# A change to a kernel

A Trainium2 kernel in raw Bass. Each change is traced through the code before it is run; then its result is given, and at the end why.

## The inputs

From the reference program:

~~~python
D_MODEL = 1024
BATCH = 1
SEQ = 512
DEPTH = 2
GRID_W = 64
N_HEADS = 16
N_KV_HEADS = 4
HEAD_DIM = D_MODEL // N_HEADS
GROUP = N_HEADS // N_KV_HEADS
Q_BLOCK = 128
ROPE_THETA = 10000.0
ATTN_QKV = N_HEADS * HEAD_DIM + 2 * N_KV_HEADS * HEAD_DIM
GLA_HEADS = 4
GLA_DK = D_MODEL // 2 // GLA_HEADS
GLA_DV = D_MODEL // GLA_HEADS
GLA_QK = GLA_HEADS * GLA_DK
GLA_V = GLA_HEADS * GLA_DV
GATE_RANK = 16
GATE_TAU = 16.0
GLA_CHUNK = 64
GLA_IN = 2 * GLA_QK + 2 * GLA_V + 2 * GATE_RANK
D_FF = 4 * D_MODEL
N_MIXERS = 2
N_ATTN = (DEPTH + 1) // 2
N_GLA = DEPTH // 2
EPS = 1e-6
DEPTH_2 = 1
CHUNK = 64
HEAD_DIM_2 = 64
A_HEADS = 4
A_LEFT_CHUNKS = 8
A_MAX_REL = 128
B_HEADS = 4
C_HEADS = 4
IDX_HEADS = 4
IDX_DIM = 64
TOPK_MAX = 256
N_BRANCH = 3
MIX_W = 256
D_FF_2 = 2816
CONV_W = 3
NEG = -1e30
N_IN = sum(COL_SIZES)
_drawn_inputs = setup_inputs
def setup_inputs(seed=0):
    out = dict(first_inputs(seed))
    for name, value in second_inputs(seed + 1).items():
        if name != "x":
            out[name + "_2"] = value
    return out
def setup_inputs(seed=0):
    import zlib
    import numpy as np
    out = dict(_drawn_inputs(seed))
    spreads = {}
    factors = {'attn_q_norm': 5.477,
     'attn_k_norm': 5.869,
     'b_ada_2': 2.711,
     'b_gate_2': 27.701,
     'rel_table_2': 4.588,
     'conv_b_2': 8.0,
     'gla_b_gate': 2.755}
    for name, (base, spread) in spreads.items():
        noise = np.random.default_rng([zlib.crc32(name.encode()), seed]).standard_normal(out[name].shape)
        drawn = base * np.exp(spread * noise) if base else spread * noise
        out[name] = __import__('jax').numpy.asarray(drawn.astype(out[name].dtype))
    for name, factor in factors.items():
        out[name] = (out[name] * factor).astype(out[name].dtype)
    return out
~~~

## The kernel

This version passes the check below. Parts that the changes do not touch are left out, as marked.

~~~python
from contextlib import ExitStack
import numpy as np
import concourse.bass as bass
import concourse.mybir as mybir
F32 = mybir.dt.float32
F32R = mybir.dt.float32r
ALU = mybir.AluOpType
ACT = mybir.ActivationFunctionType
AX = mybir.AxisListType.X
P = 128
S = 512
D = 1024
KT = D // P
TT = S // P
# ... lines 15 to 17 left out
HD = 64
D_FF = 4096
MLP_UNITS = D_FF // 256
# ... lines 21 to 23 left out
CH = 64
# ... lines 25 to 29 left out
N_QKV, N_PROJ, N_MLP, N_GLA, N_MIX = 6, 4, 2 * MLP_UNITS, 13, 26
N_FFN = 3 * FFN_UNITS
B_QKV = 0
B_WO0 = B_QKV + N_QKV
# ... lines 34 to 44 left out
PRM = {}
# ... lines 46 to 52 left out
IDENT, HALVES, ROT_A, ROT_B, CAUSAL, ADMIT = (P * i for i in range(6))
RESET = 6 * P
N_CON = RESET + S
def build(nc, xT_d, wb_d, ada_d, prm_d, con_d, rope_d, gup_d, rel_d, sel_d, out_d):
    with ExitStack() as ctx:
        def sb(name, shape, dt=F32, scope=ctx):
            return scope.enter_context(nc.sbuf_tensor(name, shape, dt))
        def sem(name):
            return ctx.enter_context(nc.semaphore(name))
# ... lines 62 to 84 left out
        ps = ctx.enter_context(nc.psum_tensor("ps", [P, 8, S], F32))
        trow = sq[:].rearrange("p a (b s) -> p (a b) s", s=S)
        def pc(name, i=0, n=1):
            return prm[:, PRM[name] + i:PRM[name] + i + n]
        cact = pc("c", 0, KT)
        def mat(at):
            return con[:, at:at + P]
        def scoped(specs):
            with ExitStack() as scope:
                return {n: sb(n, s, d, scope) for n, s, d in specs}
        with ExitStack() as scope:
            at_ = {n: sb(n, s, d, scope) for n, s, d in [
                ("a_q2", [P, 16, S], F32R), ("a_kh", [P, 4, S], F32R), ("a_kl", [P, 4, S], F32R),
# ... lines 98 to 107 stand in the diff
            ("m_xhi", [P, KT, S], F32R), ("m_xlo", [P, KT, S], F32R)])
        with ExitStack() as scope:
            gl = {n: sb(n, s, F32, scope) for n, s in [
                ("g_q", [P, 2, GLA_H, S]), ("g_k", [P, 2, GLA_H, S]), ("g_v", [P, TT, D]), ("g_r", [P, KT, S]),
                ("g_a", [P, 2, TT, P]), ("g_dec", [P, 2, GLA_H, NCH]), ("g_tot", [P, GLA_H, NCH]), ("g_dec2", [P, 2, GLA_H, TT])]}
            with ExitStack() as s2:
                gl.update({n: sb(n, s, F32, s2) for n, s in [
                    ("g_x", [P, GLA_H, S]), ("g_t", [P, GLA_H, S]), ("g_z", [32, S]), ("g_up", [32, 2, S])]})
            with ExitStack() as s2:
                gl.update({n: sb(n, s, F32, s2) for n, s in [
                    ("g_s", [P, 2, TT, GLA_DV]), ("g_kd", [P, 2, S]), ("g_kt", [P, 2, TT, P])]})
        with ExitStack() as scope:
            mx = {n: sb(n, s, d, scope) for n, s, d in [("x_yhi", [P, 6, S], F32R)]}
            with ExitStack() as s2:
                mx.update({n: sb(n, s, F32, s2) for n, s in [("x_pad", [P, 2, S]), ("x_braw", [P, 4, 256])]})
# ... lines 123 to 148 left out
        x_in = [sem(f"x_in{c}") for c in range(4)]
        prm_in, con_in, rope_in, rope2_in, gup_in = map(sem, ("prm_in", "con_in", "rope_in", "rope2_in", "gup_in"))
        ones_set, ident_set = sem("ones_set"), sem("ident_set")
        w_in = [sem("w_in0"), sem("w_in1")]
        hi_done, split_done = sem("hi_done"), sem("split_done")
        block_done = sem("block_done")
        n_sq, n_ssq, n_std, n_fold = sem("n_sq"), sem("n_ssq"), sem("n_std"), sem("n_folded")
        n_row, n_hi, n_app, n_gained = sem("n_row"), sem("n_hi"), sem("n_app"), sem("n_gained")
        chain = sem("dve_chain")
        achain = sem("act_chain")
        out_st = sem("out_st")
        links = {"d": 0, "a": 0}
        def link(dve, ins):
            links["d"] += 1
            ins.then_inc(chain, 1)
            dve.wait_ge(chain, links["d"])
        def alink(act, ins):
            links["a"] += 1
            ins.then_inc(achain, 1)
            act.wait_ge(achain, links["a"])
        def split_hi(act, b, slot):
            act.wait_ge(w_in[slot], _land(b, slot))
            if not (isinstance(b, int) and b < 2):
                act.wait_ge(block_done, b - 1)
            act.activation(w_hi[:, slot], w_raw[:, slot], ACT.Copy).then_inc(hi_done, 1)
        def _land(b, slot):
            return 16 * (b // 2 + 1) if isinstance(b, int) else (b - slot) * 8 + 16
        def split_lo(dve, b, slot):
            dve.wait_ge(hi_done, b + 1)
            dve.tensor_tensor(w_lo[:, slot], w_raw[:, slot], w_hi[:, slot].bitcast(F32), ALU.subtract).then_inc(split_done, 1)
        def quarter_hi(act, b, slot, i):
            if i == 0:
                act.wait_ge(w_in[slot], _land(b, slot))
                act.wait_ge(block_done, b - 1)
# ... lines 183 to 186 left out
        def quarter_lo(dve, b, slot, i):
            if i == 0:
                dve.wait_ge(hi_done, b + 1)
            w = slice(512 * i, 512 * i + 512)
            ins = dve.tensor_tensor(w_lo[:, slot, w], w_raw[:, slot, w], w_hi[:, slot, w].bitcast(F32), ALU.subtract)
            if i == 3:
                ins.then_inc(split_done, 1)
        def next_hi(act, b, slot):
            if not (isinstance(b, int) and b >= N_BLOCKS):
                split_hi(act, b, slot)
# ... lines 197 to 205 left out
        def pe_block(pe, b, slot, hh, pair, rows=None, ntiles=2, each=None, tiles=range(KT)):
            pe.wait_ge(split_done, b + 1)
            for k in tiles:
                if rows is not None:
                    pe.wait_ge(n_app, rows + k + 1)
                if each is not None:
                    each(k)
                for n in range(ntiles):
                    last = three(pe, ps[:, 2 * pair + n, :], wtile(slot, k * 256 + n * P),
                                 (hh[0][:, k, :], hh[1][:, k, :]), k == 0, k == KT - 1)
            return last.then_inc(block_done, 1) if KT - 1 in tiles else last
        def pe_token_block(pe, b, slot, pair, width=256, count=True, after=None):
            pe.wait_ge(split_done, b + 1)
            for t in range(TT):
                out = ps[:, 2 * pair + t // 2, (t % 2) * 256:(t % 2) * 256 + width]
                for k in range(KT):
                    rows = slice(t * P, (t + 1) * P)
                    w = slice(k * 256, k * 256 + width)
                    pe.matmul(out, h_hi[:, k, rows], w_hi[:, slot, w], start=k == 0, stop=False)
                    pe.matmul(out, h_lo[:, k, rows], w_hi[:, slot, w], start=False, stop=False)
                    last = pe.matmul(out, h_hi[:, k, rows], w_lo[:, slot, w], start=False, stop=k == KT - 1)
                if after is not None and t < TT - 1:
                    after(t)
            return last.then_inc(block_done, 1) if count else last
        two = lambda ap: ap.rearrange("p (a s) -> p a s", a=2)
        def pair_(i):
            return ps[:, 2 * i:2 * i + 2, :]
        HH = (h_hi, h_lo)
        def squares(n):
            return {5: mx["x_sq"], 7: ff["f_c"]}.get(n, sq)
        G_ROOT, G_BOTH = con[:, IDENT + 80:IDENT + 88], con[:, IDENT + 88:IDENT + 96]
# ... lines 237 to 243 left out
        n_half = sem("n_half")
        def third_square(n):
            return (ff["f_r"][:, 1] if n == 8 else ml["m_r"][:, 0]).rearrange("p (a s) -> p a s", a=2)
        def act_square(act, n, j, src):
            if n in APART and j >= 2:
                if j == 3:
                    act.wait_ge(n_fold, 2 * FOLDED.index(n) + 1)
                to = third_square(n) if j == 2 else two(sq[:, 1])
                for i in range(2):
                    scale = G_ROOT[:, 2 * j + i:2 * j + i + 1] if n == 4 else 1.0
# ... lines 254 to 266 left out
            to = squares(n)[:, square_slot(n, j)].rearrange("p (a s) -> p a s", a=2)
# ... lines 268 to 288 left out
        def pool_fold(pool, n):
            for j in (1,) if n in APART else (1, 2):
# ... lines 291 to 293 left out
                pool.tensor_tensor(squares(n)[:, 0], squares(n)[:, 0], squares(n)[:, 1], ALU.add).then_inc(n_fold, 1)
        def dve_fold(dve, n):
            dve.wait_ge(n_sq, 4 * n + 3)
            dve.wait_ge(n_fold, 2 * FOLDED.index(n) + 1)
            dve.tensor_tensor(two(sq[:, 0]), two(sq[:, 0]), third_square(n), ALU.add).then_inc(n_fold, 1)
        def act_std(act, n, bank):
            act.wait_ge(n_ssq, ssq_before(n + 1))
            to = X_R4[:] if n == 5 else rstd[:]
            alink(act, act.activation(to, ps[:, bank, :], ACT.Ln, bias=EPS2 if n == 4 else pc("eps"), scale=1.0 / D))
            act.activation(to, to, ACT.Exp, scale=-0.5).then_inc(n_std, 1)
        def dve_rstd(dve, n):
            dve.wait_ge(n_std, n + 1)
        def act_norm_h(act, n, m, bank, shift=None):
            act_std(act, n, bank)
            for k in range(KT):
                act.wait_ge(n_row, 8 * m + k + 1)
                if shift is None:
                    act.activation(h_hi[:, k, :], trow[:, k % 4], ACT.Copy).then_inc(n_hi, 1)
                else:
                    act.activation(h_hi[:, k, :], trow[:, k % 4], ACT.Identity, bias=shift[:, k:k + 1]).then_inc(n_hi, 1)
        def dve_norm_h(dve, n, m, gain, shift=None):
            dve_rstd(dve, n)
            for k in range(KT + 1):
                if k < KT:
                    if k >= 4:
                        dve.wait_ge(n_app, 8 * n + k - 3)
                    dve.scalar_tensor_tensor(out=trow[:, k % 4], in0=x[:, k, :], scalar=gain[:, k:k + 1], in1=rstd[:],
                                             op0=ALU.mult, op1=ALU.mult).then_inc(n_row, 1)
                if k >= 1:
# ... lines 323 to 326 left out
                    if shift is None:
                        dve.tensor_tensor(h_lo[:, i, :], trow[:, i % 4], hi, ALU.subtract).then_inc(n_app, 1)
                    else:
                        dve.scalar_tensor_tensor(out=h_lo[:, i, :], in0=trow[:, i % 4], scalar=shift[:, i:i + 1], in1=hi,
                                                 op0=ALU.add, op1=ALU.subtract).then_inc(n_app, 1)
        def dve_norm_x(dve, n, gain, k):
            if k == 0:
                dve_rstd(dve, n)
            dve.scalar_tensor_tensor(out=x[:, k, :], in0=x[:, k, :], scalar=gain[:, k:k + 1], in1=X_R4[:],
                                     op0=ALU.mult, op1=ALU.mult).then_inc(n_app, 1)
        def both_gains_dve(dve):
# ... lines 338 to 340 left out
            dve.tensor_tensor(G_BOTH, gf, gain2[:, 0, :], ALU.mult).then_inc(g_both, 1)
# ... lines 342 to 346 left out
        g_both = sem("g_both")
        def dve_norm_add(dve, n, gain):
            dve_rstd(dve, n)
            for k in range(KT + 1):
                if k < KT:
                    if k >= 4:
                        dve.wait_ge(n_app, 8 * n + k - 3)
                    dve.scalar_tensor_tensor(out=trow[:, k % 4], in0=y[:, k, :], scalar=gain[:, k:k + 1], in1=rstd[:],
                                             op0=ALU.mult, op1=ALU.mult).then_inc(y_row, 1)
                if k >= 1:
                    i = k - 1
                    dve.wait_ge(y_row, 8 * ynorms[n] + i + 1)
                    dve.tensor_tensor(x[:, i, :], x[:, i, :], trow[:, i % 4], ALU.add).then_inc(n_app, 1)
        y_row = sem("y_row")
        ynorms = {6: 0, 8: 1}
        proj_ev = sem("proj_ev")
        def mlp_hi(act, i, j):
            for k in (2 * j, 2 * j + 1):
                act.activation(ml["m_xhi"][:, k, :], x[:, k, :], ACT.Copy, scale=pc("norm_mlp", 8 * i + k)).then_inc(n_gained, 1)
        def mlp_lo(dve, i, j):
            for k in (2 * j, 2 * j + 1):
                dve.wait_ge(n_gained, 8 * i + k + 1)
                dve.scalar_tensor_tensor(out=ml["m_xlo"][:, k, :], in0=x[:, k, :], scalar=pc("norm_mlp", 8 * i + k),
                                         in1=ml["m_xhi"][:, k, :].bitcast(F32), op0=ALU.mult, op1=ALU.subtract).then_inc(n_app, 1)
        def proj_pair(i, j):
            return 3 if j == 0 else j % 2
        def pe_proj(pe, i, b0, hh, n, bank, each, tiles=range(KT)):
# ... lines 374 to 382 left out
        def act_proj(act, i, b0, n, src, bank):
            for j in range(4):
# ... lines 385 to 391 left out
                if j == 3 and i < 2:
                    next_hi(act, b + 2, b % 2)
        def dve_proj(dve, i, b0, dst, add):
            for j in range(4):
                b = b0 + j
                dve.wait_ge(block_done, b + 1)
                d = dst[:, 2 * j:2 * j + 2, :]
                if add:
                    dve.tensor_tensor(d, d, pair_(proj_pair(i, j)), ALU.add).then_inc(proj_ev, 1)
                    dve.wait_ge(proj_ev, 4 * i + j + 1)
                    mlp_lo(dve, i, j)
                else:
                    dve.tensor_copy(d, pair_(proj_pair(i, j))).then_inc(proj_ev, 1)
                if j < 3:
# ... lines 406 to 414 stand in the diff
        own = (slice(0, 64), slice(64, P))
        A_LAG = 8
        def a_pair(j):
            return pair_((j + 1) % 2)
        def kv_heads(name, r):
            return at_[name][:].rearrange("p (g r) s -> p g r s", r=2)[:, :, r, :]
# ... lines 421 to 459 stand in the diff
                q = at_["a_q2"][:, h, qt * P:(qt + 1) * P]
                pe.matmul(ps[:, 4 + u % 4, :], q, at_["a_kh"][:, kv, :], start=True, stop=False)
                pe.matmul(ps[:, 4 + u % 4, :], q, at_["a_kl"][:, kv, :], start=False, stop=True).then_inc(a_S, 1)
# ... lines 463 to 468 stand in the diff
                for c in range(TT):
                    w = slice(c * P, (c + 1) * P)
                    last = pe.transpose(ps[:, 2 + u % 2, w], trow[:, u % 4, w], identr[:].bitcast(F32))
                last.then_inc(a_T, 1)
# ... lines 473 to 479 stand in the diff
                        pe.wait_ge(a_on, h - 1)
                kv = 2 * (h // 8) + h % 2
                half = slice(TT * (h % 2), TT * (h % 2) + TT)
                pe.matmul(ps[:, h % 2, :], at_["a_v"][:, c, kv, :], p_turned[:, half, :][:, c, :], start=c == 0, stop=c == TT - 1).then_inc(a_PV, 1)
            def project(tiles):
                pe_block(pe, B_WO0, B_WO0 % 2, a_out, proj_pair(0, 0), each=lambda k: pe.wait_ge(a_ol, k + 1), tiles=tiles)
# ... lines 486 to 491 stand in the diff
                if s >= A_LAG:
                    values(s - A_LAG)
                if 0 <= s - 3 < NU:
# ... lines 495 to 532 stand in the diff
                    act.wait_ge(a_T, u - 3)
                act.activation(trow[:, u % 4], ps[:, 4 + u % 4, :], ACT.Exp, bias=at_["a_nmax"][:, u:u + 1]).then_inc(a_exp, 1)
            def inverse(h):
                act.wait_ge(a_PV, TT * (h + 1))
                if h >= 2:
                    act.wait_ge(a_on, h - 1)
                inv = at_["a_inv"][own[h % 2]]
                act.activation(inv, ps[own[1 - h % 2], h % 2, :], ACT.Ln).then_inc(a_ln, 1)
                act.wait_ge(a_ln, h + 1)
                act.activation(inv, inv, ACT.Exp, scale=-1.0).then_inc(a_inv_s, 1)
            def out_hi(t):
                act.wait_ge(a_on, 2 * t + 2)
                act.activation(a_q2[:, t, 0, :], at_["a_o"][:, t % 2, :], ACT.Copy).then_inc(a_oh, 1)
# ... lines 546 to 553 stand in the diff
                    out_hi((s - 18) // 8)
# ... lines 555 to 592 stand in the diff
            def turned(u):
                h, qt = divmod(u, TT)
                dve.wait_ge(a_T, u + 1)
                if qt == 0 and h >= 2:
                    dve.wait_ge(a_PV, TT * (h - 1))
                half = slice(TT * (h % 2), TT * (h % 2) + TT)
                dve.tensor_copy(p_turned[:, half, qt * P:(qt + 1) * P], ps[:, 2 + u % 2, :].rearrange("p (c q) -> p c q", q=P)).then_inc(a_pt, 1)
            def normed(h):
# ... lines 601 to 603 left out
                    dve.wait_ge(a_ol, t - 1)
                dve.tensor_tensor(at_["a_o"][own[r], t % 2, :], ps[own[r], r, :], at_["a_inv"][own[r]], ALU.mult).then_inc(a_on, 1)
            for s in range(NU + 10):
                if s >= 2 and s % 2 == 0 and s - 2 < NU:
                    top(s - 2)
                if 0 <= s - 4 < NU:
# ... lines 610 to 624 stand in the diff
        m_relu, m_hi, m_lo, m_out, m_add = map(sem, ("m_relu", "m_hi_s", "m_lo_s", "m_out", "m_add"))
        def mlp_in(pe, i, u, par, b, slot, rows=None, each=None):
            c = MLP_UNITS * i + u
            if not (isinstance(u, int) and u < 2):
                pe.wait_ge(m_relu, c - 1)
            pe_block(pe, b, slot, (ml["m_xhi"], ml["m_xlo"]), par, rows=rows, each=each)
        def mlp_out(pe, i, u, par, b, slot, after=None):
# ... lines 632 to 634 left out
            for q in range(4):
# ... lines 636 to 641 left out
                last.then_inc(m_out if q < 3 else block_done, 1)
                if after is not None:
                    after(q)
        def mlp_pe(pe, i, b0, n, after_norm=None):
# ... lines 646 to 661 left out
            def after(q):
# ... lines 663 to 667 left out
        def mlp_act_in(act, i, u, par, b, slot, more=True):
            c = MLP_UNITS * i + u
            act.wait_ge(block_done, b + 1)
# ... lines 671 to 674 left out
            act.activation(r, r, ACT.Square).then_inc(m_hi, 1)
# ... lines 676 to 693 left out
        def mlp_dve_add(dve, i, u, q, b):
# ... lines 695 to 697 left out
            else:
                dve.wait_ge(block_done, b + 1)
# ... lines 700 to 702 left out
            dve.tensor_tensor(xd, xd, pair_(2 + q % 2), ALU.add).then_inc(m_add, 1)
        def mlp_dve_in(dve, i, u, par, b, slot, prev=True):
            c = MLP_UNITS * i + u
            dve.wait_ge(block_done, b + 1)
# ... lines 707 to 711 left out
            dve.scalar_tensor_tensor(out=two(r), in0=pair_(par), scalar=0.0, in1=rstd[:].unsqueeze(1).to_broadcast([P, 2, S]),
                                     op0=ALU.max, op1=ALU.mult).then_inc(m_relu, 1)
# ... lines 714 to 719 left out
            dve.tensor_tensor(ml["m_lo"][:, par], r.rearrange("p (a s) -> p a s", a=2), ml["m_hi"][:, par].bitcast(F32),
                              ALU.subtract).then_inc(m_lo, 1)
# ... lines 722 to 740 left out
        g_ev, g_ev2, g_log, g_xr, g_x2, g_b, g_e1, g_e2, g_qk = map(sem, (
            "g_ev", "g_ev2", "g_logits", "g_x_ready", "g_soft", "g_cum", "g_exp", "g_expn", "g_qk"))
        g_aT, g_ac, g_qi, g_am, g_kd, g_kT, g_kc, g_ckv, g_st, g_O, g_sq, g_ss, g_rt, g_oh, g_ol, g_row = map(sem, (
            "g_aT", "g_a_copied", "g_q_inter", "g_a_masked", "g_kd_s", "g_kT", "g_kt_s", "g_ckv", "g_states", "g_O", "g_sq",
            "g_ss", "g_root", "g_o_hi", "g_o_lo", "g_row"))
        g_or = sem("g_o_rooted")
        INV_TAU = 1.0 / 16.0
        halves = lambda ap, r: ap.rearrange("p h (n r c) -> p (h n) r c", r=2, c=CH)[:, :, r, :]
# ... lines 749 to 900 left out
        def gla_dve(dve, b0):
# ... lines 902 to 958 left out
            def states(h, d):
                prev = None
                for i, n in enumerate(chunks_of(d)):
                    to = n + 1 if d == 0 else n - 1
# ... lines 963 to 965 left out
                    else:
                        ins = dve.scalar_tensor_tensor(out=gl["g_s"][:, d, to, :], in0=gl["g_s"][:, d, prev, :],
# ... lines 968 to 973 left out
            def root(h):
                dve.wait_ge(g_rt, h + 1)
                for i in range(2):
                    if h == 0 and i == 0:
                        dve.wait_ge(n_app, 24)
                    ins = dve.scalar_tensor_tensor(out=sq[:, 1, i * S:(i + 1) * S], in0=ps[:, half_of(h) + i, :], scalar=pc("out_g", i),
                                                   in1=rstd[:], op0=ALU.mult, op1=ALU.mult)
                ins.then_inc(g_or, 1)
# ... lines 982 to 1004 left out
        def gla_pool(pool):
            for h in range(GLA_H):
                for d in range(2):
                    pool.wait_ge(g_ac, 2 * h + d + 1)
                    sign = 1 if d == 0 else -1
# ... lines 1010 to 1014 left out
        def ada_pool(pool, half):
# ... lines 1016 to 1021 left out
            for j in range(j0, j0 + HALF_ADA):
                pool.wait_ge(ada_in[j % 2], 16 * (j // 2 + 1))
                for k in range(KT):
# ... lines 1025 to 1033 left out
                    else:
                        pool.wait_ge(ada_acc_s, i)
                        ins = pool.tensor_tensor(acc, acc, ml["ada_t"][:, k % 2], ALU.add)
# ... lines 1037 to 1096 left out
        def mix_pe(pe, b0):
# ... lines 1098 to 1104 left out
            def token_part(b, slot, pair, part):
# ... lines 1106 to 1108 left out
                rows = slice(t * P, (t + 1) * P)
# ... lines 1110 to 1159 left out
            def scores(u):
# ... lines 1161 to 1180 left out
                if f == 0:
                    w = slice(max(n - 2 * P, 0), n)
                    bias = slice(P if qt == 0 else 0, 2 * P)
# ... lines 1184 to 1249 left out
        def mix_act(act, b0):
# ... lines 1251 to 1261 left out
            def values_of(pair):
                act.wait_ge(x_ones, 2)
                src = tokens(pair, 0, 256).rearrange("p t (g r d) -> p t g r d", g=2, r=2)
                dst = mx["b_v"][:].rearrange("p t (g r) n -> p t g r n", r=2)
# ... lines 1266 to 1333 left out
            def take(i, half):
# ... lines 1335 to 1344 left out
                elif half == 0:
                    p, br = i // 6, i % 3
                    for n in range(2):
                        ins = act.activation(gate_buf(p)[:, br, n * S:(n + 1) * S], ps[:, 2 * fill_pair(i) + n, :], ACT.Identity,
                                             bias=pc("b_gate", 8 * br + 2 * p + n))
# ... lines 1350 to 1373 left out
        def mix_dve(dve, b0):
            def rope(a):
                dve.wait_ge(x_aux, a + 1)
                if a == 0:
                    dve.wait_ge(rope2_in, 32)
                if a == 2:
                    dve.wait_ge(c_hi, 1)
                if a == 2:
                    dve.wait_ge(x_cosd, 1)
                for i in range(2):
                    g = mx["x_g"][:, i * S:(i + 1) * S]
                    if a < 2:
                        dve.tensor_tensor(g, g, mx["x_cos"][:], ALU.mult)
                    ins = dve.tensor_tensor(mx["x_rot"][:, i * S:(i + 1) * S], ps[:, 4 + i, :], mx["x_sin"][:], ALU.mult)
                link(dve, ins)
                rot, g = two(mx["x_rot"][:]), two(mx["x_g"][:])
                if a == 0:
                    dve.tensor_tensor(rot[:, 0, :], rot[:, 0, :], g[:, 0, :], ALU.add)
                    dve.tensor_tensor(mx["x_ki"][:, 0, :], rot[:, 1, :], g[:, 1, :], ALU.add).then_inc(x_rot, 1)
                    dve.wait_ge(x_rot, 1)
                    dve.wait_ge(c_hi, 1)
                    link(dve, dve.tensor_tensor(mx["c_kl"][:], rot[:, 0:1, :], mx["c_kh"][:].bitcast(F32), ALU.subtract))
                elif a == 1:
                    dve.tensor_tensor(mx["x_qi"][:], rot, g, ALU.add).then_inc(x_rot, 1)
                else:
                    dve.tensor_tensor(rot, rot, g, ALU.add).then_inc(x_rot, 1)
# ... lines 1400 to 1410 left out
            def bias():
                dve.wait_ge(bias_in, 16)
                raw = BIAS_RAW
                for h in range(4):
                    dve.tensor_scalar(raw[:, h, 0:P], raw[:, h, 0:P], pc("rel_far", h), None, ALU.subtract)
                    ins = dve.scalar_tensor_tensor(out=raw[:, h, P:2 * P], in0=raw[:, h, P:2 * P], scalar=pc("rel_far", h), in1=mat(ADMIT),
# ... lines 1417 to 1441 left out
            def top_k(r0, r1):
                for r in range(r0, r1):
                    at = [0, 0]
# ... lines 1445 to 1504 left out
        def mix_pool(pool, b0):
            def low(b):
                pool.wait_ge(hi_done, b + 1)
                pool.wait_ge(split_done, b)
                s_ = b % 2
                pool.tensor_tensor(w_lo[:, s_], w_raw[:, s_], w_hi[:, s_].bitcast(F32), ALU.subtract).then_inc(split_done, 1)
# ... lines 1511 to 1531 left out
            for i in range(2):
                g = mx["x_g"][:, i * S:(i + 1) * S]
                ins = pool.tensor_tensor(g, g, mx["x_cos"][:], ALU.mult)
# ... lines 1535 to 1585 left out
        def merge_act(act, b0):
# ... lines 1587 to 1591 left out
            def gate(p, br, b):
                act.wait_ge(block_done, b + 1)
                act.wait_ge(t_sum, p - 1)
                for n in range(2):
                    ins = act.activation(gate_buf(p)[:, br, n * S:(n + 1) * S], ps[:, 2 * LATE_GATES[p, br] + n, :], ACT.Sigmoid,
                                         bias=pc("b_gate", 8 * br + 2 * p + n))
# ... lines 1598 to 1621 left out
        def merge_dve(dve, b0):
            def merge(p):
                m = mx["x_m"][:, p % 2]
                for br in range(3):
# ... lines 1626 to 1637 left out
                    if br >= 1:
                        ins = dve.tensor_tensor(m, m, g, ALU.add)
# ... lines 1640 to 1642 left out
            def low(p):
                dve.wait_ge(t_sum, p + 1)
                dve.wait_ge(t_hi, p + 1)
                dve.tensor_tensor(mx["x_mlo"][:, 2 * p:2 * p + 2, :], two(mx["x_m"][:, p % 2]), mx["x_mhi"][:, 2 * p:2 * p + 2, :].bitcast(F32),
                                  ALU.subtract).then_inc(t_lo, 1)
# ... lines 1648 to 1669 left out
        def ffn_up(pe, u, b, slot, rows=None):
# ... lines 1671 to 1674 left out
        def ffn_down(pe, u, b, slot, after=None):
# ... lines 1676 to 1691 left out
        def ffn_pe(pe, b0, n):
# ... lines 1693 to 1702 left out
            ffn_down(pe, FFN_UNITS - 1, b0 + 3 * FFN_UNITS - 1, (b0 + 3 * FFN_UNITS - 1) % 2,
                     after=lambda q: pe_ssq(pe, n, q - 2, 2) if q >= 2 else None)
            pe_ssq(pe, n, 2, 2)
            pe_ssq(pe, n, 3, 2)
        def ffn_act(act, b0, n):
            def unit(u, b, d, first=False, last=False):
# ... lines 1709 to 1714 left out
                for i in range(2):
                    ins = act.activation(ff["f_c"][:, p_, i * S:(i + 1) * S], ps[:, i, :], ACT.Identity,
                                         bias=ff["f_prm"][:, p_, 4 * i + 3:4 * i + 4], scale=ff["f_prm"][:, p_, 4 * i + 2:4 * i + 3])
# ... lines 1718 to 1737 left out
        def ffn_dve(dve, b0):
            def params(u, d):
                at = PRM["conv"]
                src = prm[:, at + 8 * u:at + 8 * u + 8] if isinstance(u, int) else prm[:, bass.ds(u * 8 + at, 8)]
                dve.tensor_scalar(ff["f_prm"][:, d % 2, :], src, 1.0, None, ALU.mult).then_inc(f_pr, 1)
            def add(u, q, b):
# ... lines 1744 to 1750 left out
                dve.tensor_tensor(yd, yd, pair_(2 + q % 2), ALU.add).then_inc(f_add, 1)
            def unit(u, b, d, first=False, last=False):
# ... lines 1753 to 1755 left out
                for tap, shift, s_ in ((1, 1, f_t1), (0, 2, f_conv)):
                    for i in range(2):
                        c = ff["f_c"][:, p_, i * S + shift:(i + 1) * S]
                        ins = dve.scalar_tensor_tensor(out=c, in0=ps[:, i, 0:S - shift], scalar=ff["f_prm"][:, p_, 4 * i + tap:4 * i + tap + 1],
# ... lines 1760 to 1766 left out
                dve.wait_ge(block_done, b + 2)
# ... lines 1768 to 1770 left out
                dve.tensor_tensor(two(ff["f_r"][:, p_]), two(ff["f_c"][:, p_]), pair_(1), ALU.mult).then_inc(f_gm, 1)
# ... lines 1772 to 1778 left out
                dve.tensor_tensor(ff["f_lo"][:, p_], two(ff["f_r"][:, p_]), ff["f_hi"][:, p_].bitcast(F32), ALU.subtract).then_inc(f_ls, 1)
# ... lines 1780 to 1809 left out
def program(nc, block, e):
# ... lines 1811 to 1814 left out
    def _(sp):
# ... lines 1816 to 1822 left out
        sp.dma_start(e["at_"]["a_cos"][:], e["rope_d"][0]).then_inc(e["rope_in"], 16)
        sp.dma_start(e["at_"]["a_sin"][:], e["rope_d"][1]).then_inc(e["rope_in"], 16)
# ... lines 1825 to 1854 left out
    def _(pool):
# ... lines 1856 to 1858 left out
        pool.wait_ge(e["block_done"], B_MLP0)
# ... lines 1860 to 1903 left out
    def _(dve):
# ... lines 1905 to 1910 left out
        dve.tensor_copy(e["identr"][:], e["mat"](IDENT)).then_inc(e["ident_set"], 1)
# ... lines 1912 to 1933 left out
    def _(pe):
# ... lines 1935 to 1937 left out
        e["pe_proj"](pe, 0, B_WO0, e["a_out"], 1, 6, lambda k: pe.wait_ge(e["a_ol"], k + 1), tiles=(KT - 1,))
# ... lines 1939 to 1941 left out
        e["pe_proj"](pe, 1, B_WO1, e["HH"], 3, 6, lambda k: pe.wait_ge(e["g_ol"], k + 1))
# ... lines 1943 to 1945 left out
        e["merge_pe"](pe, B_MERGE)
        e["pe_proj"](pe, 2, B_WOUT, (e["mx"]["x_mhi"], e["mx"]["x_mlo"]), 6, 6, lambda k: pe.wait_ge(e["t_lo"], k // 2 + 1))
        e["pe_sums"](pe, 7, 2)
        e["ffn_pe"](pe, B_FFN, 8)
def pack_block(w):
    return w.reshape(KT, P, 256).transpose(1, 0, 2).reshape(P, 2048)
def pack_wide(w):
# ... lines 1953 to 1958 stand in the diff
    out = []
# ... lines 1960 to 1967 stand in the diff
        b = [pack_wide(w2[256 * u:256 * u + 256]) for u in range(MLP_UNITS)]
        seq = [a[0]]
        for u in range(1, MLP_UNITS):
            seq += [a[u], b[u - 1]]
        return seq + [b[-1]]
    out += mlp(i["mlp_w_in"][0], i["mlp_w_out"][0])
    w = i["gla_w_in"][0]
    z = np.concatenate([w[:, 3072:3104], zeros(D, 224)], 1)
    out += [pack_block(z)] + cols(w[:, 0:1024]) + cols(w[:, 1024:2048]) + cols(w[:, 2048:3072])
    out += cols(i["gla_w_o"][0])
# ... lines 1978 to 1980 left out
    small = np.concatenate([c(1860, 64), c(1860, 64), c(1536, 4), c(2244, 4), zeros(D, 120)], 1)
    dup = np.concatenate([c(1796, 64)] * 2 + [c(2180, 64)] * 2, 1)
# ... lines 1983 to 1989 left out
    out += cols(i["w_out_2"][0])
    up = i["w_up_2"][0]
    a, g = cols(up[:, :D_FF2]), cols(up[:, D_FF2:])
    dn = [pack_wide(i["w_down_2"][0][256 * u:256 * u + 256]) for u in range(FFN_UNITS)]
    out += [a[0], g[0]]
    for u in range(1, FFN_UNITS):
        out += [a[u], g[u], dn[u - 1]]
    out.append(dn[-1])
    return np.stack(out)
def small_parameters(i):
    halves = lambda v: np.concatenate([v, v])[:, None]
    pad = lambda v: np.concatenate([v, zeros(P - len(v))])[:, None]
# ... lines 2002 to 2008 stand in the diff
    return np.ascontiguousarray(np.concatenate(parts, 1))
def constants():
    con = zeros(P, N_CON)
    r = np.arange(P)
    con[:, IDENT:IDENT + P] = np.eye(P)
    con[:, HALVES:HALVES + P] = (r[:, None] // 64 == r[None] // 64)
    for at, half in ((ROT_A, 16), (ROT_B, 32)):
        for m in range(P):
            if m % (2 * half) < half:
                con[m + half, at + m] = -1.0
            else:
                con[m - half, at + m] = 1.0
    con[:, CAUSAL:CAUSAL + P] = np.where(r[None] <= r[:, None], 0.0, NEG)
    con[:, ADMIT:ADMIT + P] = np.where(r[None] // CH <= r[:, None] // CH, 0.0, NEG)
    con[:, RESET:RESET + S] = (np.arange(S) % CH != 0)
    return con
def rope_tables():
    f = np.float32
    theta = f(10000.0)
    t, d = np.arange(S), np.arange(P) % 64
    inv = theta ** (-np.arange(0, 32, 2, dtype=f) / f(32))
    pos = np.where((d < 32)[:, None], (t // 64)[None], (t % 64)[None]).astype(f)
# ... lines 2031 to 2037 stand in the diff
    i = {k: np.asarray(v) for k, v in inputs.items()}
    up = zeros(32, 2, S)
    up[0:16, 0] = i["gla_w_gate_up"][0, 0]
    up[16:32, 1] = i["gla_w_gate_up"][0, 1]
    rel = i["rel_table_2"][0]
    rel_rows = np.concatenate([np.repeat(rel[:, 256:], 127, 1), rel[:, 1:][:, ::-1]], 1)
    rel_tile = np.lib.stride_tricks.sliding_window_view(rel_rows, 2 * P, 1)[:, ::-1].transpose(1, 0, 2)
    ada = i["w_ada_2"][0]
    arrays = {
        "xT": np.ascontiguousarray(i["x"][0].T),
        "wb": weight_blocks(i),
        "ada": np.stack([pack_block(ada[:, 256 * j:256 * j + 256]) for j in range(N_ADA)]),
        "prm": small_parameters(i), "con": constants(), "rope": rope_tables(), "gup": up,
        "rel": np.ascontiguousarray(rel_tile),
# ... lines 2052 to 2059 left out
~~~

## The check

Each version is built for the chip and then run in the instruction-level simulator with its race detector on. The run must end, and the outputs must be finite and agree with the reference within bounds. A version can fail by a data race, a semaphore race, a deadlock, NaN or inf, wrong values, a read of memory that it has not written, or a refusal by the build. The simulator fills memory that was never written with NaN and refuses most reads of bytes that still belong to an earlier tile.

## Change 1, to the kernel above

~~~diff
--- before.py
+++ after.py
@@ -98,10 +98,11 @@
                 ("a_v", [P, TT, 4, P], F32), ("a_nmax", [P, 64], F32)]}
             with ExitStack() as s2:
                 at_.update({n: sb(n, s, F32, s2) for n, s in [
-                    ("a_sq", [P, 2, 1024]), ("a_g", [P, 2, 1024]), ("a_rs", [P, 1024]), ("a_rot", [P, 1024]),
+                    ("a_sq", [P, 1024]), ("a_g", [P, 2, 1024]), ("a_sw", [P, 2, 1024]), ("a_rot", [P, 2, 1024]), ("a_rs", [P, 1024]),
                     ("a_cos", [P, S]), ("a_sin", [P, S])]})
             with ExitStack() as s2:
-                at_.update({n: sb(n, s, F32, s2) for n, s in [("a_o", [P, 2, S]), ("a_inv", [P, S])]})
+                at_.update({n: sb(n, s, F32, s2) for n, s in [
+                    ("a_pad0", [P, 2, 1024]), ("a_o", [P, 2, S]), ("a_pad1", [P, 1024]), ("a_inv", [P, S])]})
         ml = scoped([
             ("m_hi", [P, 2, 2, S], F32R), ("m_lo", [P, 2, 2, S], F32R), ("m_r", [P, 2, 1024], F32),
             ("ada_w", [P, 2, 2048], F32), ("ada_t", [P, 2, 256], F32), ("ada_acc", [P, HALF_ADA, 256], F32),
@@ -406,9 +407,12 @@
                     next_lo(dve, b + 2, b % 2)
         a_raw, a_aux, a_rs, a_rows, a_qhi, a_ready, a_vset, a_v_in, a_dup = map(sem, (
             "a_raw", "a_aux", "a_rs_s", "a_rows", "a_qhi", "a_ready", "a_vset", "a_v_in", "a_dup"))
+        a_swap = (sem("a_swapped0"), sem("a_swapped1"))
         a_S, a_top, a_exp, a_T, a_pt, a_PV, a_ln, a_inv_s, a_on, a_oh, a_ol = map(sem, (
             "a_scores", "a_max", "a_exp", "a_turned", "a_p_turned", "a_pv", "a_ln", "a_inv_s", "a_o_norm", "a_o_hi", "a_o_lo"))
-        V_BLOCK = N_QKV - 1
+        V_BLOCK, LAST = 4, 4
+        BLOCK_OF = (0, 1, 2, 3, 5)
+        twice_row = lambda row: row.unsqueeze(1).to_broadcast([P, 2, S])
         NU = 4 * 16
         a_q2 = at_["a_q2"][:].rearrange("p (t r) s -> p t r s", r=2)
         a_out = (a_q2[:, :, 0, :], a_q2[:, :, 1, :])
@@ -421,39 +425,39 @@
         def v_heads(name, r):
             return at_[name][:].rearrange("p t (g r) n -> p t g r n", r=2)[:, :, :, r, 64 * r:64 * r + 64]
         def v_tokens(r):
-            return ps[:, 0:2, :].rearrange("p a (b g r d) -> p (a b) g r d", b=2, g=2, r=2)[:, :, :, r, :]
+            return ps[:, 2:4, :].rearrange("p a (b g r d) -> p (a b) g r d", b=2, g=2, r=2)[:, :, :, r, :]
         def attn_pe(pe):
-            def aux(j):
-                a = j
+            def aux(a):
                 if a == 0:
                     pe.wait_ge(con_in, 16)
                 pe.wait_ge(a_raw, a + 1)
                 if a >= 1:
-                    pe.wait_ge(a_rows, a)
+                    pe.wait_ge(a_rs, a)
                 for i in range(2):
-                    pe.matmul(ps[:, 4 + i, :], mat(HALVES), at_["a_sq"][:, a % 2, i * S:(i + 1) * S], start=True, stop=True)
-                for i in range(2):
-                    last = pe.matmul(ps[:, 6 + i, :], mat(ROT_A), at_["a_g"][:, a % 2, i * S:(i + 1) * S], start=True, stop=True)
+                    last = pe.matmul(ps[:, (0 if a == LAST else 4) + i, :], mat(HALVES), at_["a_sq"][:, i * S:(i + 1) * S], start=True, stop=True)
                 last.then_inc(a_aux, 1)
             for j in range(N_QKV):
                 b = B_QKV + j
                 if j >= 2:
                     pe.wait_ge(a_raw, j - 1)
                 if j == V_BLOCK:
-                    pe_token_block(pe, b, b % 2, (j + 1) % 2, after=lambda t: aux(j - 1) if t == 1 else None)
+                    pe_token_block(pe, b, b % 2, (j + 1) % 2, after=lambda t: aux(j - 1) if t == 0 else None)
+                elif j == 0 or j > V_BLOCK:
+                    pe_block(pe, b, b % 2, HH, (j + 1) % 2, rows=0 if j == 0 else None)
                 else:
-                    pe_block(pe, b, b % 2, HH, (j + 1) % 2, rows=0 if j == 0 else None)
-                    if j >= 1:
-                        aux(j - 1)
+                    pe_block(pe, b, b % 2, HH, (j + 1) % 2, tiles=range(2))
+                    aux(j - 1)
+                    pe_block(pe, b, b % 2, HH, (j + 1) % 2, tiles=range(2, KT))
             def scores(u):
                 h, qt = divmod(u, TT)
                 if u == 0:
-                    pe.wait_ge(a_rs, V_BLOCK)
-                    pe.wait_ge(a_rows, V_BLOCK)
+                    pe.wait_ge(a_rs, LAST)
                     pe.wait_ge(a_dup, 64)
                     pe.wait_ge(a_ready, 2)
                 if u == 4 * TT:
-                    pe.wait_ge(a_ready, V_BLOCK)
+                    pe.wait_ge(a_ready, LAST)
+                if u == 12 * TT:
+                    pe.wait_ge(a_ready, LAST + 1)
                 if u >= 4:
                     pe.wait_ge(a_exp, u - 3)
                 kv = 2 * (h // 8) + h % 2
@@ -463,6 +467,7 @@
             def turn(u):
                 if u == 0:
                     pe.wait_ge(ident_set, 1)
+                    pe.wait_ge(a_v_in, 2)
                 pe.wait_ge(a_exp, u + 1)
                 if u >= 2:
                     pe.wait_ge(a_pt, u - 1)
@@ -473,7 +478,7 @@
             def values(u):
                 h, c = divmod(u, TT)
                 if u == 0:
-                    pe.wait_ge(a_v_in, 2)
+                    pe.wait_ge(a_rs, LAST + 1)
                 if c == 0:
                     pe.wait_ge(a_pt, TT * h + TT)
                     if h >= 2:
@@ -486,6 +491,8 @@
             for s in range(NU + A_LAG):
                 if s < NU:
                     scores(s)
+                if s == 2:
+                    aux(LAST)
                 if s == NU + 3:
                     pe.wait_ge(a_exp, NU)
                     project(range(2))
@@ -495,38 +502,41 @@
                     turn(s - 3)
             project(range(2, KT - 1))
         def attn_act(act):
-            def root(j):
-                a = j
+            def evacuate(a):
+                j = BLOCK_OF[a]
+                act.wait_ge(block_done, B_QKV + j + 1)
+                if a >= 1:
+                    act.wait_ge(a_aux, a)
+                if a >= 2:
+                    act.wait_ge(a_rows, a - 1)
+                act.activation(two(at_["a_sq"][:]), a_pair(j), ACT.Square)
+                act.activation(two(at_["a_g"][:, a % 2]), a_pair(j), ACT.Copy, scale=pc("kg" if a == 0 else "qg")).then_inc(a_raw, 1)
+            def root(a):
                 act.wait_ge(a_aux, a + 1)
                 if a >= 1:
                     act.wait_ge(a_rows, a)
-                alink(act, act.activation(two(at_["a_rs"][:]), ps[:, 4:6, :], ACT.Ln, bias=pc("eps"), scale=1.0 / HD))
+                at = 0 if a == LAST else 4
+                alink(act, act.activation(two(at_["a_rs"][:]), ps[:, at:at + 2, :], ACT.Ln, bias=pc("eps"), scale=1.0 / HD))
                 act.activation(at_["a_rs"][:], at_["a_rs"][:], ACT.Exp, scale=-0.5).then_inc(a_rs, 1)
-            def q_hi(j):
-                a = j
+            def q_hi(a):
                 act.wait_ge(a_rows, a + 1)
                 for r in range(2):
                     dst = kv_heads("a_kh", r)[own[r]] if a == 0 else a_q2[own[r], 2 * a - 2:2 * a, r, :]
-                    act.activation(dst, two(at_["a_rot"][own[r]]), ACT.Copy).then_inc(a_qhi, 1)
+                    act.activation(dst, two(at_["a_rot"][own[r], a % 2]), ACT.Copy).then_inc(a_qhi, 1)
             def take_v():
                 act.wait_ge(block_done, B_QKV + V_BLOCK + 1)
                 act.wait_ge(a_vset, 1)
                 for r in range(2):
                     act.activation(v_heads("a_v", r), v_tokens(r), ACT.Copy).then_inc(a_v_in, 1)
             for j in range(V_BLOCK):
-                b = B_QKV + j
-                act.wait_ge(block_done, b + 1)
-                if j >= 2:
-                    act.wait_ge(a_aux, j - 1)
-                    act.wait_ge(a_ready, j - 1)
-                act.activation(two(at_["a_sq"][:, j % 2]), a_pair(j), ACT.Square)
-                act.activation(two(at_["a_g"][:, j % 2]), a_pair(j), ACT.Copy, scale=pc("kg" if j == 0 else "qg")).then_inc(a_raw, 1)
-                next_hi(act, b + 2, b % 2)
+                evacuate(j)
+                next_hi(act, B_QKV + j + 2, (B_QKV + j) % 2)
                 if j >= 1:
-                    root(j - 1)
                     q_hi(j - 1)
-            root(V_BLOCK - 1)
-            q_hi(V_BLOCK - 1)
+                root(j)
+            take_v()
+            next_hi(act, B_QKV + V_BLOCK + 2, (B_QKV + V_BLOCK) % 2)
+            q_hi(LAST - 1)
             def probs(u):
                 act.wait_ge(a_top, u // 2 + 1)
                 if u >= 4:
@@ -546,8 +556,12 @@
             for s in range(NU + 11):
                 if 0 <= s - 2 < NU:
                     probs(s - 2)
+                if s == 0:
+                    evacuate(LAST)
                 if s == 4:
-                    take_v()
+                    root(LAST)
+                if s == 14:
+                    q_hi(LAST)
                 if s >= 12 and s % TT == 0:
                     inverse((s - 12) // TT)
                 if s >= 18 and s % 8 == 2:
@@ -555,38 +569,47 @@
                 if 6 <= s < 10:
                     quarter_hi(act, B_WO0 + 1, (B_WO0 + 1) % 2, s - 6)
         def attn_dve(dve):
-            def rope(j):
-                a = j
-                dve.wait_ge(a_aux, a + 1)
+            def cosine(a):
+                dve.wait_ge(a_raw, a + 1)
                 if a == 0:
                     dve.wait_ge(rope_in, 32)
-                if a >= 1:
-                    dve.wait_ge(a_qhi, 2 * a)
-                for i in range(2):
-                    g = at_["a_g"][:, a % 2, i * S:(i + 1) * S]
-                    dve.tensor_tensor(g, g, at_["a_cos"][:], ALU.mult)
-                    ins = dve.tensor_tensor(at_["a_rot"][:, i * S:(i + 1) * S], ps[:, 6 + i, :], at_["a_sin"][:], ALU.mult)
-                link(dve, ins)
-                link(dve, dve.tensor_tensor(at_["a_rot"][:], at_["a_rot"][:], at_["a_g"][:, a % 2], ALU.add))
+                if a >= 2:
+                    dve.wait_ge(a_qhi, 2 * a - 2)
+                dve.tensor_tensor(two(at_["a_rot"][:, a % 2]), two(at_["a_g"][:, a % 2]), twice_row(at_["a_cos"][:]), ALU.mult)
+            def sine(a):
+                dve.wait_ge(a_swap[a % 2], 64 * (a // 2 + 1))
+                sw = two(at_["a_sw"][:, a % 2])
+                link(dve, dve.tensor_tensor(sw, sw, twice_row(at_["a_sin"][:]), ALU.mult))
+            def rotated(a):
+                rot = at_["a_rot"][:, a % 2]
+                link(dve, dve.tensor_tensor(rot, rot, at_["a_sw"][:, a % 2], ALU.add))
+            def rooted(a):
+                rot = at_["a_rot"][:, a % 2]
                 dve.wait_ge(a_rs, a + 1)
-                dve.scalar_tensor_tensor(out=at_["a_rot"][:], in0=at_["a_rot"][:], scalar=1.0 if j == 0 else HD ** -0.5,
+                dve.scalar_tensor_tensor(out=rot, in0=rot, scalar=1.0 if a == 0 else HD ** -0.5,
                                          in1=at_["a_rs"][:], op0=ALU.mult, op1=ALU.mult).then_inc(a_rows, 1)
-                dve.wait_ge(a_rows, a + 1)
-                for r in range(2):
-                    dve.wait_ge(a_qhi, 2 * a + r + 1)
-                    rot = two(at_["a_rot"][own[r]])
-                    if a == 0:
-                        ins = dve.tensor_tensor(kv_heads("a_kl", r)[own[r]], rot, kv_heads("a_kh", r)[own[r]].bitcast(F32), ALU.subtract)
-                    else:
-                        at = slice(2 * a - 2, 2 * a)
-                        ins = dve.tensor_tensor(a_q2[own[1 - r], at, r, :], rot, a_q2[own[r], at, r, :].bitcast(F32), ALU.subtract)
-                ins.then_inc(a_ready, 1)
-                dve.wait_ge(a_ready, a + 1)
-            for j in range(V_BLOCK):
+            def low(a, r):
+                if r == 0:
+                    dve.wait_ge(a_rows, a + 1)
+                dve.wait_ge(a_qhi, 2 * a + r + 1)
+                rot = two(at_["a_rot"][own[r], a % 2])
+                if a == 0:
+                    ins = dve.tensor_tensor(kv_heads("a_kl", r)[own[r]], rot, kv_heads("a_kh", r)[own[r]].bitcast(F32), ALU.subtract)
+                else:
+                    at = slice(2 * a - 2, 2 * a)
+                    ins = dve.tensor_tensor(a_q2[own[1 - r], at, r, :], rot, a_q2[own[r], at, r, :].bitcast(F32), ALU.subtract)
+                if r == 1:
+                    ins.then_inc(a_ready, 1)
+            for j in range(V_BLOCK + 1):
                 next_lo(dve, B_QKV + j + 2, (B_QKV + j) % 2)
                 if j >= 1:
-                    rope(j - 1)
-            rope(V_BLOCK - 1)
+                    for r in range(2):
+                        low(j - 1, r)
+                if j < V_BLOCK:
+                    cosine(j)
+                    sine(j)
+                    rotated(j)
+                    rooted(j)
             def top(u):
                 dve.wait_ge(a_S, u + 2)
                 dve.tensor_reduce(at_["a_nmax"][:, u:u + 2], ps[:, 4 + u % 4:6 + u % 4, :], AX, ALU.max, negate=True).then_inc(a_top, 1)
@@ -610,15 +633,36 @@
                     turned(s - 4)
                 if s >= 13 and s % TT == 1:
                     normed((s - 13) // TT)
-                if 10 <= s < 14:
-                    quarter_lo(dve, B_WO0 + 1, (B_WO0 + 1) % 2, s - 10)
+                if s == 6:
+                    cosine(LAST)
+                if s == 8:
+                    sine(LAST)
+                if s == 10:
+                    rotated(LAST)
+                if s == 12:
+                    rooted(LAST)
+                if s in (16, 18):
+                    low(LAST, s // 2 - 8)
+                if 20 <= s < 24:
+                    quarter_lo(dve, B_WO0 + 1, (B_WO0 + 1) % 2, s - 20)
         def attn_pool(pool):
             pool.memset(at_["a_v"][:], 1.0).then_inc(a_vset, 1)
+            def swap(a):
+                pool.wait_ge(a_raw, a + 1)
+                if a >= 2:
+                    pool.wait_ge(a_rows, a - 1)
+                for i in range(4):
+                    to, of = slice(32 * i, 32 * i + 32), slice(32 * (i ^ 1), 32 * (i ^ 1) + 32)
+                    pool.dma_start(at_["a_sw"][to, a % 2], at_["a_g"][of, a % 2]).then_inc(a_swap[a % 2], 16)
+            swap(0)
+            swap(1)
             pool.wait_ge(a_ready, 1)
             for name in ("a_kh", "a_kl"):
                 for r in range(2):
                     kv = kv_heads(name, r)
                     pool.dma_start(kv[own[1 - r]], kv[own[r]]).then_inc(a_dup, 16)
+            for a in range(2, LAST + 1):
+                swap(a)
             for t in range(KT):
                 pool.wait_ge(a_oh, t + 1)
                 pool.tensor_tensor(a_q2[:, t, 1, :], at_["a_o"][:, t % 2, :], a_q2[:, t, 0, :].bitcast(F32), ALU.subtract).then_inc(a_ol, 1)
@@ -1953,6 +1997,7 @@
     return w.reshape(2, P, 1024).transpose(1, 0, 2).reshape(P, 2048)
 def columns(v):
     return v.reshape(-1, P).T
+ROPE_ORDER = np.arange(64).reshape(2, 2, 16).transpose(1, 0, 2).reshape(-1)
 def zeros(*shape):
     return np.zeros(shape, np.float32)
 def weight_blocks(i):
@@ -1960,8 +2005,10 @@
     cols = lambda w, order=None: [pack_block(w[:, 256 * j:256 * j + 256]) for j in range(w.shape[1] // 256)]
     w = i["attn_w_qkv"][0]
     heads = [8 * (t // 4) + 4 * par + t % 4 for t in range(8) for par in range(2)]
-    wq = np.concatenate([w[:, 64 * h:64 * h + 64] for h in heads], 1)
-    out += [pack_block(w[:, 1024:1280])] + cols(wq) + [pack_block(w[:, 1280:1536])]
+    wq = np.concatenate([w[:, 64 * h + ROPE_ORDER] for h in heads], 1)
+    wk = np.concatenate([w[:, 1024 + 64 * h + ROPE_ORDER] for h in range(4)], 1)
+    q = cols(wq)
+    out += [pack_block(wk)] + q[:3] + [pack_block(w[:, 1280:1536]), q[3]]
     out += cols(i["attn_w_o"][0].reshape(16, HD, D)[heads].reshape(D, D))
     def mlp(w1, w2):
         a = cols(w1)
@@ -2002,7 +2049,7 @@
     conv = np.concatenate([i["conv_w_2"][0], i["conv_b_2"]], 0)
     conv = conv.reshape(4, FFN_UNITS, 2, P).transpose(3, 1, 2, 0).reshape(P, -1)
     parts = [columns(i["norm_mix"].reshape(-1)), columns(i["norm_mlp"].reshape(-1)), columns(i["final_norm"]),
-             halves(i["attn_q_norm"][0]), halves(i["attn_k_norm"][0]), columns(i["gla_b_gate"].reshape(-1)),
+             halves(i["attn_q_norm"][0][ROPE_ORDER]), halves(i["attn_k_norm"][0][ROPE_ORDER]), columns(i["gla_b_gate"].reshape(-1)),
              columns(i["gla_out_norm"].reshape(-1)), columns(i["b_ada_2"].reshape(-1)), columns(i["norm_g_2"].reshape(-1)),
              columns(i["b_gate_2"].reshape(-1)), pad(i["b_forget_2"][0]), conv, columns(i["c_2"].reshape(-1)),
              np.full((P, 1), EPS, np.float32), np.tile(i["rel_table_2"][0, :, -1][None], (P, 1))]
@@ -2031,7 +2078,9 @@
     ang = pos * inv[d % 16][:, None]
     inv2 = theta ** (-np.arange(0, 64, 2, dtype=f) / f(64))
     ang2 = t.astype(f)[None] * inv2[d % 32][:, None]
-    return np.stack([np.cos(ang), np.sin(ang), np.cos(ang2), np.sin(ang2)]).astype(f)
+    order = np.concatenate([ROPE_ORDER, 64 + ROPE_ORDER])
+    sign = np.where(np.arange(P) % 64 < 32, f(-1), f(1))[:, None]
+    return np.stack([np.cos(ang)[order], sign * np.sin(ang)[order], np.cos(ang2), np.sin(ang2)]).astype(f)
 def kernel(**inputs):
     import concourse.bacc as _bacc
     from concourse.bass_utils import run_bass_kernel_spmd as _launch
~~~

### Trace

1. Hunks in order.
 - Tiles: `a_sq` loses its double buffer, `a_rot` gains one, `a_sw` is new; `a_pad0`/`a_pad1` displace `a_o` and `a_inv` in the overlapping scope.
 - Names: semaphores `a_swap[2]`; `V_BLOCK, LAST = 4, 4`; `BLOCK_OF = (0,1,2,3,5)`; `twice_row`.
 - PE: V tokens move to banks 2-3; `aux` drops the ROT_A matmul, writes banks 4-5 (0-1 for a=4), and is placed between tiles 2 and 3 of blocks 1-3; `scores`, `turn`, `values` get new waits; `aux(LAST)` is at s=2.
 - ACT: `evacuate`, `root`, `q_hi` are reordered; the fifth group runs inside the score loop.
 - DVE: `rope` becomes `cosine`, `sine`, `rotated`, `rooted`, `low`; `quarter_lo` moves to s=20..23.
 - Pool: `swap(a)` is four DMAs that exchange 32-partition blocks.
 - Host: `ROPE_ORDER` on q, k, gains and tables; block order k, q0-q2, v, q3.

2. Rope arithmetic. `np.arange(64).reshape(2, 2, 16).transpose(1, 0, 2)` puts the first half of both axes in rows 0-31 and the second halves in 32-63. ROT_A gave row m<16 of each 32 the value -x[m+16], and the other +x[m-16]. The new partner is at distance 32, which `i ^ 1` on 32-row blocks supplies. The sign is -1 for rows below 32, and cos and sin use the same order. q and k share the permutation, so their dot products keep their value; `HALVES` sums all 64 rows regardless of order; both gains are permuted. V is not permuted, and `attn_w_o` keeps its order. The values are right.

3. Block order. Group 4 is block 5. Heads for group a are 4(a-1)..4a-1 in `a_q2`. u=0 needs `a_ready` 2 (groups 0, 1); u=16 needs 4 (groups 2, 3); u=48, head 12, needs 5. Each agrees with its group.

4. PSUM in projection. Pairs are (j+1)%2: j=4 uses banks 2-3, last used by j=2 and freed by `a_raw` 3, which is `j - 1`. j=5 uses banks 0-1, last used by j=3, freed by `a_raw` 4. `v_tokens` reads `ps[:, 2:4, :]`, matching j=4. The token block's start at t=1 clears bits in bank 2 only after t=0's group has ended, and `aux(3)` between them uses banks 4-5. Splitting `pe_block` keeps `start=k == 0`, `stop=k == KT - 1` and one `block_done`. Does a start in `aux` spoil the open group in block 2? The Trainium skill's PSUM page confines the clear to the bank written, and the banks differ. `aux(a)` waits `a_rs` a, so root(a-1) has read banks 4-5.

5. PSUM in attention. scores(0) writes bank 4 after `a_rs` 4, root(3). Turns write banks 2-3; turn(0) waits `a_v_in` 2. ACT evacuates banks 0-1 at s=0 and increments `a_raw` to 5; `aux(LAST)` waits for that, then writes banks 0-1. root(4) reads them, and values(0) waits `a_rs` 5. PE has also passed `a_v_in` in turn(0) before values(0), so the replaced wait loses nothing.

6. Buffers.
 - `a_sq`: Square(a) waits `a_aux` a, so aux(a-1) has read it.
 - `a_g[a%2]`: evacuate(2) waits `a_rows` 1; rooted(0) follows sine(0), which waited 64 on `a_swap[0]`, so DMA reads and cosine(0) are over.
 - `a_sw[a%2]`: swap(2) waits `a_rows` 1, after rotated(0).
 - `a_rot[a%2]`: cosine(2) waits `a_qhi` 2, both q_hi(0) copies; low(0) precedes it on DVE, ahead of the linked sine(1) and rotated(1).
 - `a_rs`: root(a) waits `a_rows` a.
 DVE read-after-write: the skill's VectorE page warns that the DRAIN does not make a same-engine read-after-write safe. All dependent pairs are covered.

7. `a_swap` counts. a=0,2,4 reach 64,128,192 on one semaphore; a=1,3 reach 64,128 on the other. The DMA page warns against two in-flight users of one semaphore. swap(2) waits `a_rows` 1, after sine(0) consumed 64; swap(4) waits `a_rows` 3, after sine(2) consumed 128. Each wait is for the full sum of its four DMAs, and with the next batch on its semaphore held back until after it, no early fill can satisfy it.

8. Deadlock, startup. ACT: evacuate(0), hi(2), root(0). PE block 1 runs tiles 0-1, then aux(0) on `a_raw` 1. DVE: lo(2), cosine(0), sine(0), rooted(0) on `a_rs` 1. Pool issues swap(0) on `a_raw` 1. ACT: evacuate(1) needs `block_done` 2, hi(3), q_hi(0), root(1). DVE j=1: lo(3), low(0), then cosine(1). Pool: swap(1) on `a_raw` 2, then the duplications on `a_ready` 1, then swap(2). Middle trip j=3: evacuate(3) needs `block_done` 4, `a_aux` 3 from block 3, `a_rows` 2. End: take_v needs `block_done` 5, hi(6), q_hi(3); DVE j=4 does lo(6) and low(3), both before the score loop. No cycle.

9. Deadlock, score loop. PE s=2 aux(4) needs ACT s=0. ACT s=2 probs(0) needs top(0), which needs scores 0 and 1, issued before aux(4). Root(4) at ACT s=4 precedes values(0) at PE s=8. DVE cosine at s=6 needs `a_qhi` 6, long met; sine at s=8 needs swap(4), which needs only `a_raw` 5 and `a_rows` 3. Rooted at s=12 precedes top(12) at s=14, on which ACT's s=14 probs(12), then q_hi(4), depend. low(4) at s=16 and 18 needs that q_hi; ACT reaches it on top(12), already issued. scores(48) is far later. The moved `quarter_lo` at s=20 needs `hi_done` 8 from ACT s=9; its consumer is the projection's second block. It closes.

10. Overlapping scope, as stacked in order: bytes are `a_sq` 0-4095, `a_g` 4096-12287, `a_sw` 12288-20479, then `a_rot`, `a_rs`. Over them `a_o` takes 8192-12287, which is `a_g` slot 1, and `a_inv` 16384-18431, inside `a_sw` slot 1. Group 4 uses slot 0, so only group 3 matters. normed(0), DVE s=13, follows sine(3)'s wait for swap(3). inverse(0) on ACT follows q_hi(3)'s `a_rows` 4, after rotated(3). The pads put both over slot 1.

11. Does the 8192-byte growth meet another scope? The attention scope rises to 57600 + 36864 = 94464 bytes. By the printed shapes (GLA_H 4, NCH 8, GLA_DV 256), `g_up` lies near 88576-92671 of its scope, now under `a_rs`/`a_cos`, where nothing of attention lay. The line that loads `g_up` is left out, so whether it waits cannot be seen. The mixer's size is also hidden, so no space total forms. This stays a residual risk.

12. Legality. The swap DMAs move equal 32-row blocks of one dtype, with dim 0 carrying partitions. `twice_row` is a stride-0 read on an input. Two-input DVE operands start in the same partition; `low` has both inputs in `own[r]`. Pool touches no PSUM. All new bytes have writers: `a_sw` rows by four DMAs covering 0-127.

13. Forecast: every dependency printed closes. The riskiest new access is `a_o`/`a_inv` over live group buffers, closed by sine(3)'s `a_swap` wait and by `a_rows` 4 on ACT. The remaining doubt is the hidden `g_up` load. A pass is expected.

Verdict before the run: it passes the check (chance of passing: 77 in 100).

### Result

The version passed the check. It also gave the right result on a Trainium2 chip.

## Why change 1 passed

A near version failed with a semaphore race:

~~~text
SemaphoreRace: Pool (I-256) increments semaphore 140:a_swapped from 64 to 80 and is not ordered after DVE (I-3160)'s wait for it >= 64, which can be met by Pool (I-251) (incremented it to 16), Pool (I-252) (incremented it to 32), Pool (I-253) (incremented it to 48), Pool (I-254) (incremented it to 64) and also by Pool (I-252) (incremented it to 32), Pool (I-253) (incremented it to 48), Pool (I-254) (incremented it to 64) and this update: on hardware the wait may pass after either.
~~~

From that version to this one:

~~~diff
--- before.py
+++ after.py
@@ -406,6 +406,7 @@
                 if j < 3:
                     next_lo(dve, b + 2, b % 2)
-        a_raw, a_aux, a_rs, a_rows, a_qhi, a_ready, a_vset, a_v_in, a_dup, a_swap = map(sem, (
-            "a_raw", "a_aux", "a_rs_s", "a_rows", "a_qhi", "a_ready", "a_vset", "a_v_in", "a_dup", "a_swapped"))
+        a_raw, a_aux, a_rs, a_rows, a_qhi, a_ready, a_vset, a_v_in, a_dup = map(sem, (
+            "a_raw", "a_aux", "a_rs_s", "a_rows", "a_qhi", "a_ready", "a_vset", "a_v_in", "a_dup"))
+        a_swap = (sem("a_swapped0"), sem("a_swapped1"))
         a_S, a_top, a_exp, a_T, a_pt, a_PV, a_ln, a_inv_s, a_on, a_oh, a_ol = map(sem, (
             "a_scores", "a_max", "a_exp", "a_turned", "a_p_turned", "a_pv", "a_ln", "a_inv_s", "a_o_norm", "a_o_hi", "a_o_lo"))
@@ -577,5 +578,5 @@
                 dve.tensor_tensor(two(at_["a_rot"][:, a % 2]), two(at_["a_g"][:, a % 2]), twice_row(at_["a_cos"][:]), ALU.mult)
             def sine(a):
-                dve.wait_ge(a_swap, 64 * (a + 1))
+                dve.wait_ge(a_swap[a % 2], 64 * (a // 2 + 1))
                 sw = two(at_["a_sw"][:, a % 2])
                 link(dve, dve.tensor_tensor(sw, sw, twice_row(at_["a_sin"][:]), ALU.mult))
@@ -653,5 +654,5 @@
                 for i in range(4):
                     to, of = slice(32 * i, 32 * i + 32), slice(32 * (i ^ 1), 32 * (i ^ 1) + 32)
-                    pool.dma_start(at_["a_sw"][to, a % 2], at_["a_g"][of, a % 2]).then_inc(a_swap, 16)
+                    pool.dma_start(at_["a_sw"][to, a % 2], at_["a_g"][of, a % 2]).then_inc(a_swap[a % 2], 16)
             swap(0)
             swap(1)
~~~

The easiest place to break is the count on the swap DMAs. `swap(0)` and `swap(1)` stand next to each other on Pool, and `swap(1)` waits only for `a_raw` 2, so its four DMAs can be in flight before `sine(0)` has taken its wait.

The near version put both on one `a_swap` and waited `64 * (a + 1)`. The message names DVE's wait for 64 and a later Pool update "from 64 to 80". The wait could be met by three of the first four increments plus that update. With `64 * (a + 1)` only `sine(0)` waits for 64; in Pool's order the first four increments are `swap(0)`'s, and the fifth, from 64 to 80, is the first DMA of `swap(1)`. `sine(0)` could then read `a_sw` slot 0 before all four blocks had landed.

The passing code uses `a_swap[a % 2]`. The next user of semaphore 0 is `swap(2)`, which waits `a_rows` 1. `rooted(0)` gives that after `sine(0)` has waited for 64. `swap(3)` waits `a_rows` 2 in the same way, and `swap(4)` waits `a_rows` 3.

The rule comes from the message, and the Trainium skill's DMA page agrees: one semaphore per in-flight slot, because a later DMA's early completions can fill the count. The near version on a chip: not run.

The trace in hindsight. The forecast was right. Step 7 decided it: it asked whether two batches could share a semaphore in flight, and closed that with `a_rows` 1 and 3 and the full sums 64, 128 and 192.

Step 11 is false in one point: "now under `a_rs`/`a_cos`". With `a_rs` at 86272-90367, `a_cos` at 90368-92415 and `a_sin` at 92416-94463, a `g_up` at 88576-92671 also reaches 256 bytes into `a_sin`. Its totals 57600, 36864 and 94464 recount correctly. Step 1's "between tiles 2 and 3" fits only a count from one: in the code's `k`, `aux` stands between tiles 1 and 2, as step 8's "tiles 0-1, then aux(0)" has it.

That step rested on the left-out load of `g_up` and hidden sizes. The pass settles that the build found space and that the detector met no race there; the correct chip result agrees but shows no ordering.

To carry over. When a change moves data by several DMAs per batch with two buffers, check that each increment of a semaphore by a second batch is ordered after the wait for the first or after the increments that this wait counted, and give each buffer its own semaphore where it can.
